# A change to a kernel

A Trainium2 kernel in raw Bass. Each change is traced through the code before it is run; then its result is given, and at the end why.

## The inputs

From the reference program:

~~~python
D_MODEL = 1024
BATCH = 1
SEQ = 256
DEPTH = 1
LRU_HEADS = 8
LRU_WIDTH = D_MODEL // 2
LRU_HEAD_DIM = LRU_WIDTH // LRU_HEADS
LRU_CONV = 4
LRU_C = 8.0
ATTN_HEADS = 8
ATTN_WIDTH = D_MODEL // 2
HEAD_DIM = ATTN_WIDTH // ATTN_HEADS
MIX_WIDTH = LRU_WIDTH + ATTN_WIDTH
IN_WIDTH = 2 * LRU_WIDTH + 3 * ATTN_WIDTH
MOBA_BLOCK = 256
MOBA_TOPK = 3
Q_CHUNK = 32
D_FF = 2816
FFN_CONV = 3
EPS = 1e-6
kernel_name = 'hybrid_rglru_moba_convffn'
_drawn_inputs = setup_inputs
def setup_inputs(seed: int = 0) -> dict:
    key = jax.random.key(seed)
    ks = jax.random.split(key, 24)
    f32 = jnp.float32
    def nrm(k, shape, scale):
        return jax.random.normal(k, shape, f32) * scale
    def gain(k, n):
        return 1.0 + 0.05 * jax.random.normal(k, (DEPTH, n), f32)
    u = jax.random.uniform(ks[11], (DEPTH, LRU_WIDTH), f32, 0.9, 0.999)
    a_base = u ** (1.0 / LRU_C)
    return {
        'x': nrm(ks[0], (BATCH, SEQ, D_MODEL), 1.0),
        'mix_norm_g': gain(ks[1], D_MODEL),
        'w_in': nrm(ks[2], (DEPTH, D_MODEL, IN_WIDTH), D_MODEL ** -0.5),
        'lru_conv_w': nrm(ks[3], (DEPTH, LRU_CONV, LRU_WIDTH), LRU_CONV ** -0.5),
        'lru_conv_b': nrm(ks[4], (DEPTH, LRU_WIDTH), 0.02),
        'lru_w_a': nrm(ks[5], (DEPTH, LRU_HEADS, LRU_HEAD_DIM, LRU_HEAD_DIM), LRU_HEAD_DIM ** -0.5),
        'lru_b_a': nrm(ks[6], (DEPTH, LRU_WIDTH), 0.02),
        'lru_w_i': nrm(ks[7], (DEPTH, LRU_HEADS, LRU_HEAD_DIM, LRU_HEAD_DIM), LRU_HEAD_DIM ** -0.5),
        'lru_b_i': nrm(ks[8], (DEPTH, LRU_WIDTH), 0.02),
        'lru_lambda': jnp.log(a_base) - jnp.log1p(-a_base),
        'q_norm_g': gain(ks[9], HEAD_DIM),
        'k_norm_g': gain(ks[10], HEAD_DIM),
        'lru_out_g': gain(ks[12], LRU_WIDTH),
        'attn_out_g': gain(ks[13], ATTN_WIDTH),
        'w_out': nrm(ks[14], (DEPTH, MIX_WIDTH, D_MODEL), MIX_WIDTH ** -0.5),
        'ffn_norm_g': gain(ks[15], D_MODEL),
        'w_up': nrm(ks[16], (DEPTH, D_MODEL, 2 * D_FF), D_MODEL ** -0.5),
        'ffn_conv_w': nrm(ks[17], (DEPTH, FFN_CONV, 2 * D_FF), FFN_CONV ** -0.5),
        'ffn_conv_b': nrm(ks[18], (DEPTH, 2 * D_FF), 0.02),
        'w_down': nrm(ks[19], (DEPTH, D_FF, D_MODEL), D_FF ** -0.5),
    }
def setup_inputs(seed=0):
    import zlib
    import numpy as np
    out = dict(_drawn_inputs(seed))
    spreads = {}
    factors = {'lru_b_a': 21.553, 'lru_b_i': 8.0, 'ffn_conv_b': 4.836}
    for name, (base, spread) in spreads.items():
        noise = np.random.default_rng([zlib.crc32(name.encode()), seed]).standard_normal(out[name].shape)
        drawn = base * np.exp(spread * noise) if base else spread * noise
        out[name] = jnp.asarray(drawn.astype(out[name].dtype))
    for name, factor in factors.items():
        out[name] = (out[name] * factor).astype(out[name].dtype)
    return out
~~~

## The kernel

This version passes the check below. Parts that the changes do not touch are left out, as marked.

~~~python
from contextlib import ExitStack
import concourse.bass as bass
from concourse import mybir
F32 = mybir.dt.float32
F32R = mybir.dt.float32r
ACT = mybir.ActivationFunctionType
ALU = mybir.AluOpType
AX_X = mybir.AxisListType.X
P = 128
HALF = P // 2
D_MODEL = 1024
SEQ = 256
LRU_WIDTH = 512
LRU_HEADS = 8
LRU_HEAD_DIM = LRU_WIDTH // LRU_HEADS
LRU_CONV = 4
LRU_C = 8.0
ATTN_WIDTH = 512
HEADS = 8
HEAD_DIM = ATTN_WIDTH // HEADS
D_FF = 2816
FFN_CONV = 3
EPS = 1e-6
KC = D_MODEL // P
TT = SEQ // P
LC = LRU_WIDTH // P
STEPS = D_FF // P
UNIT = 1024
RAW = 6
RING = 6
WARM_UP = 11
F_CUT = 384
POOL_HEADS = 4
MASKED = -3.0e38
KEYS = [P, 2 * P]
KEY_AT = [0, P]
SCORES = sum(KEYS)
U_Q, U_K, U_X, U_Y, U_V, U_O = 0, 4, 8, 12, 16, 20
VECTOR_HI = (1, 0, 2, 17, 18, 20, 19, 31)
VECTOR_AHEAD = (20, 31)
U_FFN = 28
U_SPARE = U_FFN + 2
LOOP_STEPS = 4
PASSES = (STEPS - 2) // LOOP_STEPS
LOOP_UNITS = 3 * LOOP_STEPS
LAG = 2
PEELED = LAG + LOOP_STEPS
U_LAST = U_FFN + 3 * STEPS - 1
UNITS = U_LAST + 1
DMAS = UNITS // 2
assert LRU_WIDTH == ATTN_WIDTH
assert (STEPS - 2) % LOOP_STEPS == 0 and LOOP_UNITS % RING == 0 and LOOP_UNITS == 2 * RAW and UNITS % 2 == 0
def up_units(s):
    at = U_FFN + max(3 * s - 1, 0)
    return at, at + 1
def down_unit(s):
    return U_LAST if s == STEPS - 1 else U_FFN + 3 * s + 4
CONSUMED = list(range(U_FFN))
# ... lines 59 to 61 left out
USED = {u: n + 1 for n, u in enumerate(CONSUMED)}
assert sorted(USED) == list(range(UNITS))
HI_ORDER = ((0, 2), (0, 3), (1, 0), (1, 1), (1, 2), (1, 3), (0, 4), (0, 5), (1, 4), (1, 5),
            (0, 6), (0, 7), (1, 6), (1, 7))
LO_ORDER = ((0, 2), (0, 3), (1, 0), (1, 1), (1, 2), (1, 3), (0, 4), (1, 4), (0, 5), (1, 5),
            (0, 6), (1, 6), (0, 7), (1, 7))
LO_UNITS = (1, 0)
MIX_G, CONV_W, CONV_B, B_A, B_I, LAMBDA = 0, 8, 24, 28, 32, 36
LRU_G, ATTN_G, FFN_G, Q_G, K_G = 40, 44, 48, 56, 57
FFN_W, FFN_B = 58, 58 + FFN_CONV * 2 * STEPS
N_PAR = FFN_B + 2 * STEPS
def build_layer(nc, x, stream, params, gates, out):
    with ExitStack() as ctx:
        def sb(name, shape, dt=F32):
            return ctx.enter_context(nc.sbuf_tensor(name, shape, dt))
        def sem(name):
            return ctx.enter_context(nc.semaphore(name))
        bank = [ctx.enter_context(nc.psum_tensor(f"bank{b}", [P, 512], F32)) for b in range(8)]
        raw = [sb(f"raw{r}", [P, 2 * UNIT]) for r in range(RAW)]
        w_hi = [sb(f"w_hi{r}", [P, UNIT], F32R) for r in range(RING)]
        w_lo = [sb(f"w_lo{r}", [P, UNIT], F32R) for r in range(RING)]
        x_tok = sb("x_tok", [P, TT, D_MODEL])
        h_both = sb("h_both", [P, KC, 2, SEQ], F32R)
        h_hi, h_lo = h_both[:, :, 0, :], h_both[:, :, 1, :]
# ... lines 86 to 107 left out
        def flat(t):
            return t[:, :, :].rearrange("p c t -> p (c t)")
# ... lines 110 to 120 left out
        x_norm = [flat(decay), flat(gate_i)]
# ... lines 122 to 126 left out
        eps = small[:, 0:1]
        x_ss, x_rms, x_rstd = small[:, 2:4], small[:, 4:6], small[:, 6:8]
        x_ss_first = small[:, 92:93]
        lam_u, lam_z, lam_z2, lam_s, log_c = (small[:, 8 + 4 * j:12 + 4 * j] for j in range(5))
# ... lines 131 to 139 left out
        warm_out = small[:, 1:2]
        qk_ss, qk_rms, qk_rstd = (small[:, 104 + 32 * j:136 + 32 * j].rearrange("p (g h) -> p g h", h=HEADS)
                                  for j in range(3))
        raw_landed = [sem(f"raw_landed{r}") for r in range(RAW)]
        x_rest = sem("x_rest")
        x_landed = [sem(f"x_landed{m}") for m in range(TT)]
        par_landed, gain_landed = sem("par_landed"), sem("gain_landed")
        gates_landed = sem("gates_landed")
        out_stored = sem("out_stored")
        hi_done, lo_done, unit_used = sem("hi_done"), sem("lo_done"), sem("unit_used")
        ones_done, consts = sem("ones_done"), sem("consts")
        dist_done = sem("dist_done")
        warm, x_normed = sem("warm"), [sem(f"x_normed{m}") for m in range(TT)]
        plain_done = sem("plain_done")
        x_sq, x_mean_done = sem("x_sq"), sem("x_mean_done")
        own_hi, q_scale_done, f_added = sem("own_hi"), sem("q_scale_done"), sem("f_added")
        x_rms_done, x_rec = sem("x_rms_done"), sem("x_rec")
        xT, hT_hi, hT_lo = [sem(f"xT{m}") for m in range(TT)], sem("hT_hi"), sem("hT_lo")
        conv_base, conv_done = sem("conv_base"), sem("conv_done")
        gates_done, gates_read = sem("gates_done"), sem("gates_read")
        lam_exp, log_c_done = sem("lam_exp"), sem("log_c_done")
        decay_done, a2_done, one_m_a2, root_done = sem("decay_done"), sem("a2_done"), sem("one_m_a2"), sem("root_done")
        lru_in, scan_done = sem("lru_in"), sem("scan_done")
        y_joined = sem("y_joined")
        ygate_done, y_done, y_sq_done, y_chunks = sem("ygate_done"), sem("y_done"), sem("y_sq_done"), sem("y_chunks")
# ... lines 165 to 188 left out
        def raw_unit(u):
            return raw[(u // 2) % RAW][:, UNIT * (u % 2):UNIT * (u % 2 + 1)]
        def hi_tile(u):
            return w_spare if u == U_SPARE else w_hi[u % RING]
        def by_chunk(tile):
            return tile[:, :].rearrange("p (kc n) -> p kc n", kc=KC)
        def up_bank(s, which):
            return bank[(0, 1, 6, 7)[2 * (s % 2) + which]]
        Q_ACC, K_ACC, X_ACC = bank[0:2], bank[2:4], bank[4:8]
        Y_SIDES, V_ACC = bank[2:4], bank[4:6]
        QK_T = bank[0:4]
        S_BANK, P_BANK = (*bank[0:4], *bank[0:2], *bank[4:6]), (*bank[6:8], *bank[0:2])
        OUT_T, A_ACC = bank[5], (bank[4], bank[2])
        Y_PIECES = ((0, slice(0, 512), bank[0][:, 0:512]), (0, slice(512, 1024), bank[1][:, 0:512]),
                    (1, slice(0, 512), bank[6][:, 0:512]), (1, slice(512, 1024), bank[7][:, 0:512]))
        A_PIECES = ((0, slice(0, 512), bank[2][:, 0:512]), (0, slice(512, 1024), bank[3][:, 0:512]),
                    (1, slice(0, 512), bank[4][:, 0:512]), (1, slice(512, 1024), bank[5][:, 0:512]))
        DOWN = (bank[4], bank[5], bank[2], bank[3])
        END_PIECES = ((0, slice(0, 512), DOWN[0][:, 0:512]), (0, slice(512, 1024), DOWN[1][:, 0:512]),
                      (1, slice(0, 512), DOWN[2][:, 0:512]), (1, slice(512, 768), DOWN[3][:, 0:256]),
                      (1, slice(768, 1024), bank[1][:, 0:256]))
        def hi_count(u):
            return u + 1 - sum(v <= u for v in VECTOR_HI)
        def lo_count(u):
            return LO_UNITS.index(u) + 1 if u in LO_UNITS else u + 1
        def x_at(m, kc):
            tile, at = (bank[2 + kc % 4], kc // 4) if m == 0 else (bank[6 + kc // 4], kc % 4)
            return tile[:, P * at:P * (at + 1)]
        GATE_ORDER = (0, 2, 1, 3)
        def gate_acc(g, c):
            at = SEQ * (1 - c // 2)
            return X_ACC[2 * (c % 2) + g][:, at:at + SEQ]
        def f_at(m, kc):
            return bank[((2, 3, 6, 4), (2, 3, 4, 5))[m][kc % 4]][:, P * (kc // 4):P * (kc // 4 + 1)]
        def a_at(c):
            return A_ACC[c // 2][:, SEQ * (c % 2):SEQ * (c % 2 + 1)]
        def slope(h):
            return 2.0 ** (-8.0 * (h + 1) / HEADS)
        def at_pass(it, per, value):
            return value if it is None else it * per + value
        block = ctx.enter_context(nc.Block())
        @block.sync
        def _(sp):
            x_t = x[0].rearrange("(m p) d -> m p d", p=P)
            sp.dma_start(x_tok[:, 0, :], x_t[0]).then_inc(x_landed[0], 16)
            sp.dma_start(raw[0][:, :], stream[0]).then_inc(raw_landed[0], 16)
            sp.dma_start(x_tok[:, 1, 0:512], x_t[1][:, 0:512]).then_inc(x_landed[1], 16)
            sp.dma_start(x_tok[:, 1, 512:1024], x_t[1][:, 512:1024]).then_inc(x_rest, 16)
            sp.dma_start(par[:, :], params).then_inc(par_landed, 16)
            for n in range(1, RAW):
                sp.dma_start(raw[n][:, :], stream[n]).then_inc(raw_landed[n], 16)
            sp.wait_ge(unit_used, 2)
            def reload(n, units_split):
                sp.wait_ge(lo_done, units_split)
                if isinstance(n, int):
                    src = stream[n]
                else:
                    src = stream[bass.ds(n, 1)].rearrange("one p c -> (one p) c")
                return src
# ... lines 248 to 255 left out
            for i, (m, cols, _) in enumerate(END_PIECES):
                sp.wait_ge(final, i + 1)
                sp.dma_start(out_t[m][:, cols], x_tok[:, m, cols]).then_inc(out_stored, 16)
            sp.wait_ge(out_stored, 16 * len(END_PIECES))
        @block.gpsimd
        def _(pool):
# ... lines 262 to 279 left out
            for h in range(POOL_HEADS):
                pool.wait_ge(row_rec_done, h // 2 + 1)
                for m in range(TT):
                    part = probs[h][:, KEY_AT[m]:KEY_AT[m] + KEYS[m]]
                    pool.tensor_scalar(part, part, row_rec[:, h, m:m + 1], None, ALU.mult).then_inc(probs_scaled, 1)
        @block.scalar
        def _(act):
            def hi(u, it=None):
                act.wait_ge(raw_landed[(u // 2) % RAW], at_pass(it, 16, 16 * (u // 2 // RAW + 1)))
                if u >= RING and u != U_SPARE:
                    act.wait_ge(unit_used, at_pass(it, LOOP_UNITS, USED[u - RING]))
                act.activation(hi_tile(u)[:, :], raw_unit(u), ACT.Copy).then_inc(hi_done, 1)
            def his(*units):
                for u in units:
                    hi(u)
            act.wait_ge(consts, 1)
            act.activation(warm_out, eps, ACT.Sqrt).then_inc(warm, 1)
            def x_square(m, cols, landed, total):
                act.wait_ge(landed, 16)
                act.activation(flat(ygate)[:, cols], x_tok[:, m, cols], ACT.Square,
                               accum_out=total).then_inc(x_sq, 1)
            def x_root(m, bias):
                act.wait_ge(x_sq, 2 * m + 1)
                act.activation(x_rms[:, m:m + 1], x_ss[:, m:m + 1], ACT.Sqrt, bias=bias,
                               scale=1.0 / D_MODEL).then_inc(x_rms_done, 1)
            def x_scale(m):
                act.wait_ge(x_rec, m + 1)
                act.activation(x_norm[m][:, 0:F_CUT], x_tok[:, m, 0:F_CUT], ACT.Copy,
                               scale=x_rstd[:, m:m + 1]).then_inc(x_normed[m], 1)
            def x_ready(m, kc):
                act.wait_ge(xT[m], kc % 4 + 1 if m == 0 else kc // 4 + 1)
            def plain(kc):
                x_ready(0, kc)
                act.activation(h_plain[:, kc, 0:P], x_at(0, kc), ACT.Copy,
                               scale=mix_g[:, kc:kc + 1]).then_inc(plain_done, 1)
            def h_part(m, kc):
                x_ready(m, kc)
                if m == 0 and kc >= 6:
                    act.wait_ge(hT_lo, LO_ORDER.index((0, kc - 4)) + 1)
                act.activation(h_hi[:, kc, P * m:P * (m + 1)], x_at(m, kc), ACT.Copy,
                               scale=mix_g[:, kc:kc + 1]).then_inc(hT_hi, 1)
            def plain_hi(kc):
                act.wait_ge(plain_done, 2)
                act.activation(h_hi[:, kc, 0:P], h_plain[:, kc, 0:P], ACT.Copy).then_inc(hT_hi, 1)
            x_square(0, slice(512, 1024), x_landed[0], x_ss[:, 0:1])
            act.wait_ge(x_mean_done, 1)
            x_root(0, x_mean[:, 0:1])
            x_scale(0)
            act.wait_ge(gain_landed, 16)
            plain(0)
            plain(1)
            h_part(0, 2)
            h_part(0, 3)
            x_square(1, slice(0, 512), x_landed[1], x_ss_first)
            x_square(1, slice(512, 1024), x_rest, x_ss[:, 1:2])
            act.wait_ge(x_mean_done, 2)
            x_root(1, x_mean[:, 1:2])
            x_scale(1)
            for at in HI_ORDER[2:14]:
                h_part(*at)
            plain_hi(0)
            plain_hi(1)
            his(3)
            his(4, 5, 6, 7, 8)
            act.wait_ge(par_landed, 16)
            def squares(g, acc, last_unit):
                act.wait_ge(unit_used, last_unit + 1)
                if g >= 1:
                    act.wait_ge(qk_sum, g)
                act.activation(sq_tok, acc[:, :], ACT.Square).then_inc(qk_sq, 1)
            def roots(g):
                act.wait_ge(qk_sum, g + TT)
                act.activation(qk_rms[:, g:g + TT, :], qk_ss[:, g:g + TT, :], ACT.Sqrt, bias=eps,
                               scale=1.0 / HEAD_DIM).then_inc(qk_rms_done, 1)
            def conv_first(c):
                act.wait_ge(unit_used, U_X + c + 1)
                w3 = CONV_W + (LRU_CONV - 1) * LC + c
                act.activation(xc[:, c, :], X_ACC[c][:, 0:SEQ], ACT.Identity, bias=par[:, CONV_B + c:CONV_B + c + 1],
                               scale=par[:, w3:w3 + 1]).then_inc(conv_base, 1)
            def exps(h):
                act.wait_ge(shifted, h + 1)
                for m in range(TT):
                    part = slice(KEY_AT[m], KEY_AT[m] + KEYS[m])
                    act.activation(probs[h][:, part], probs[h][:, part], ACT.Exp, scale=-1.0,
                                   bias=neg_max[:, h, m:m + 1],
                                   accum_out=row_sum[:, h, m:m + 1]).then_inc(probs_done, 1)
            def p_out(h):
                act.wait_ge(pT, h + 1)
                act.activation(p_T[:, h, :], P_BANK[h % 4][:, 0:SCORES], ACT.Copy).then_inc(pT_read, 1)
            squares(0, Q_ACC[0], U_K - 1)
            squares(1, Q_ACC[1], U_K - 1)
# ... lines 371 to 379 left out
            for c in range(LC):
                act.wait_ge(qkT, c + 1)
                act.activation(q_T[:, c, :], QK_T[c][:, 0:SEQ], ACT.Copy, scale=q_scale[:, c:c + 1])
                act.activation(k_T[:, c, :], QK_T[c][:, SEQ:2 * SEQ], ACT.Copy,
                               scale=par[:, K_G:K_G + 1]).then_inc(qkT_read, 1)
            his(14)
            act.activation(lam_z, par[:, LAMBDA:LAMBDA + LC], ACT.Abs).then_inc(lam_exp, 1)
            conv_first(2)
            act.wait_ge(lam_exp, 1)
            act.activation(lam_u, lam_z, ACT.Exp, scale=-1.0).then_inc(lam_exp, 1)
            exps(0)
            exps(1)
# ... lines 392 to 404 left out
            for c in range(LC):
                act.activation(decay[:, c, :], gate_r[:, c, :], ACT.Exp, scale=log_c[:, c:c + 1])
                act.activation(tanh_a[:, c, :], gate_r[:, c, :], ACT.Tanh,
                               scale=log_c[:, c:c + 1]).then_inc(decay_done, 1)
                p_out(c)
            act.wait_ge(decay_done, LC)
# ... lines 411 to 413 left out
            act.wait_ge(one_m_a2, 1)
            act.activation(flat(tanh_a), flat(tanh_a), ACT.Sqrt, scale=-1.0).then_inc(root_done, 1)
            for j in range(2):
                act.wait_ge(y_joined, 2 * j + 2)
# ... lines 418 to 421 left out
            def y_to_hi(c):
                act.activation(mix_hi[:, c, :], ygate[:, c, :], ACT.Copy,
                               scale=par[:, LRU_G + c:LRU_G + c + 1]).then_inc(y_hi, 1)
            def v_out(m):
                if m == 0:
                    act.wait_ge(v_half, 1)
                else:
                    act.wait_ge(unit_used, U_O)
                act.activation(v_tok[:, m, :], V_ACC[m][:, :], ACT.Copy).then_inc(v_ready, 1)
            v_out(0)
            his(21)
# ... lines 433 to 444 left out
            for c in range(LC):
                act.activation(mix_hi[:, LC + c, :], a_at(c), ACT.Copy,
                               scale=par[:, ATTN_G + c:ATTN_G + c + 1]).then_inc(a_hi, 1)
            his(24, 25, 26)
            act.activation(warm_out, eps, ACT.Sqrt).then_inc(warm, 1)
            act.wait_ge(out_T, 1)
            for n in range(2 * TT):
# ... lines 452 to 454 left out
            act.wait_ge(out_summed, 2 * TT)
            act.activation(out_rms, out_ss, ACT.Sqrt, bias=eps, scale=1.0 / LRU_WIDTH).then_inc(out_rms_done, 1)
            his(27)
            def f_square(i):
                m, cols, _ = A_PIECES[i]
                act.wait_ge(x2_done, i + 1)
                if i:
                    act.wait_ge(f_sq, i)
                act.activation(sq_tok[:, 0:cols.stop - cols.start], x_tok[:, m, cols], ACT.Square,
                               accum_out=f_ss[:, i:i + 1]).then_inc(f_sq, 1)
            def f_norm(m):
                last = 2 * m + 1
                act.wait_ge(f_added, m + 1)
                act.wait_ge(f_sq, last + 1)
                act.activation(f_rms[:, m:m + 1], f_ss[:, last:last + 1], ACT.Sqrt, bias=f_sum[:, m:m + 1],
                               scale=1.0 / D_MODEL).then_inc(f_rms_done, 1)
                act.wait_ge(f_rec, m + 1)
                act.activation(x_norm[m][:, 0:F_CUT], x_tok[:, m, 0:F_CUT], ACT.Copy,
                               scale=f_rstd[:, m:m + 1]).then_inc(f_normed, 1)
            def f_part(m, kc):
                tok = slice(P * m, P * (m + 1))
                act.wait_ge(fT, 4 * m + kc % 4 + 1)
                if kc >= 4:
                    act.wait_ge(fT_lo, KC * m + kc - 4 + 1)
                act.activation(h_hi[:, kc, tok], f_at(m, kc), ACT.Copy,
                               scale=par[:, FFN_G + kc:FFN_G + kc + 1]).then_inc(fT_hi, 1)
            his(U_FFN, U_FFN + 1, U_SPARE)
            f_square(0)
# ... lines 483 to 491 left out
            def ffn_cross(s, which, it=None):
                act.wait_ge(unit_used, at_pass(it, LOOP_UNITS, USED[up_units(s)[which]]))
                act.activation(cross[which][s % 2], up_bank(s, which)[:, SEQ:2 * SEQ], ACT.Copy).then_inc(cross_out, 1)
            def ffn_base(s, which, it=None):
                act.wait_ge((joined_g, joined_v)[which], at_pass(it, LOOP_STEPS, s + 1))
                if s >= 2:
                    act.wait_ge(prod_done, at_pass(it, LOOP_STEPS, s - 1))
                col = at_pass(it, LOOP_STEPS, s + which * STEPS)
                act.activation((conv_g, conv_v)[which][s % 2], joined[which][s % 2], ACT.Identity,
                               bias=par[:, bass.ds(col + FFN_B, 1)],
                               scale=par[:, bass.ds(col + (FFN_W + 4 * STEPS), 1)]).then_inc(up_base, 1)
            def ffn_gelu(s, it=None):
                act.wait_ge(conv_g_done, at_pass(it, LOOP_STEPS, s + 1))
                act.activation(gelu_g[s % 2], conv_g[s % 2], ACT.Gelu_apprx_tanh).then_inc(gelu_done, 1)
            def ffn_act_hi(s, it=None):
                act.wait_ge(prod_done, at_pass(it, LOOP_STEPS, s + 1))
                if s >= 2:
                    act.wait_ge(unit_used, at_pass(it, LOOP_UNITS, USED[down_unit(s - 2)]))
                act.activation(act_hi[:, s % 2, :], prod[s % 2], ACT.Copy).then_inc(act_hi_done, 1)
            def ffn_step(t, it=None):
                g, v = up_units(t)
# ... lines 513 to 522 left out
                ffn_gelu(t - 1, it)
            act.activation(warm_out, eps, ACT.Gelu_apprx_tanh).then_inc(warm, 1)
            his(down_unit(0))
            ffn_cross(0, 0)
# ... lines 527 to 547 left out
        def _(dve):
            links = [0]
            def link(ins):
                links[0] += 1
                ins.then_inc(chain, 1)
                dve.wait_ge(chain, links[0])
            def hi(u):
                dve.wait_ge(raw_landed[(u // 2) % RAW], 16 * (u // 2 // RAW + 1))
                if u >= RING:
                    dve.wait_ge(unit_used, u - RING + 1)
                dve.tensor_copy(w_hi[u % RING][:, :], raw_unit(u)).then_inc(own_hi, 1)
            def lo(u, it=None):
                if u in VECTOR_HI:
                    if u >= RING and u not in VECTOR_AHEAD:
                        hi(u)
                    dve.wait_ge(own_hi, VECTOR_HI.index(u) + 1)
                else:
                    dve.wait_ge(hi_done, at_pass(it, LOOP_UNITS, hi_count(u)))
                if u == U_SPARE:
                    dve.wait_ge(unit_used, USED[u - RING])
                dve.tensor_tensor(w_lo[u % RING][:, :], raw_unit(u), hi_tile(u)[:, :].bitcast(F32),
                                  ALU.subtract).then_inc(lo_done, 1)
            def los(*units):
                for u in units:
                    lo(u)
            def x_reciprocal(m):
                dve.wait_ge(x_rms_done, m + 1)
                dve.reciprocal(x_rstd[:, m:m + 1], x_rms[:, m:m + 1]).then_inc(x_rec, 1)
            def x_scale(m):
                dve.wait_ge(x_rec, m + 1)
                dve.tensor_scalar(x_norm[m][:, F_CUT:D_MODEL], x_tok[:, m, F_CUT:D_MODEL], x_rstd[:, m:m + 1], None,
                                  ALU.mult).then_inc(x_normed[m], 1)
            def x_square(m):
                dve.wait_ge(x_landed[m], 16)
                half = x_tok[:, m, 0:512]
                link(dve.tensor_tensor_reduce(flat(tanh_a)[:, 0:512], half, half, 1.0, 0.0, ALU.mult,
                                              ALU.add, x_part))
                dve.tensor_scalar(x_mean[:, 0:1], x_part, 1.0 / D_MODEL, EPS, ALU.mult, ALU.add).then_inc(x_mean_done, 1)
            def h_part(m, kc):
                done = HI_ORDER.index((m, kc)) + 1
                dve.wait_ge(hT_hi, done if m == 0 else HI_ORDER.index((1, 4 * (kc // 4) + 3)) + 1)
                tok = slice(P * m, P * (m + 1))
                dve.scalar_tensor_tensor(h_lo[:, kc, tok], x_at(m, kc), mix_g[:, kc:kc + 1],
                                         h_hi[:, kc, tok].bitcast(F32), ALU.mult, ALU.subtract).then_inc(hT_lo, 1)
            def plain_lo(kc):
                dve.wait_ge(hT_hi, len(HI_ORDER) + kc + 1)
                dve.tensor_tensor(h_lo[:, kc, 0:P], h_plain[:, kc, 0:P], h_hi[:, kc, 0:P].bitcast(F32),
                                  ALU.subtract).then_inc(hT_lo, 1)
            dve.memset(ones[:, :], 1.0).then_inc(ones_done, 1)
            x_square(0)
            x_reciprocal(0)
            x_scale(0)
            hi(1)
            los(1)
            dve.wait_ge(x_sq, 2)
            dve.tensor_scalar(x_mean[:, 1:2], x_ss_first, 1.0 / D_MODEL, EPS, ALU.mult, ALU.add).then_inc(x_mean_done, 1)
            h_part(0, 2)
            h_part(0, 3)
            x_reciprocal(1)
            x_scale(1)
            hi(0)
            hi(2)
            los(0)
            for at in LO_ORDER[2:6]:
                h_part(*at)
            los(2)
            for at in LO_ORDER[6:10]:
                h_part(*at)
            los(3)
            for at in LO_ORDER[10:14]:
                h_part(*at)
            plain_lo(0)
# ... lines 620 to 624 left out
            def head_sums(g):
                dve.wait_ge(qk_sq, g + 1)
                dve.tensor_reduce(qk_ss[:, g, :], sq_tok.rearrange("p (h d) -> p h d", h=HEADS), AX_X,
                                  ALU.add).then_inc(qk_sum, 1)
            def head_norms(g, acc):
                dve.wait_ge(qk_rms_done, g // TT + 1)
                link(dve.reciprocal(qk_rstd[:, g:g + TT, :], qk_rms[:, g:g + TT, :]))
                for m in range(TT):
                    dve.tensor_tensor(qk_tok[:, g + m, :].rearrange("p (h d) -> p h d", h=HEADS),
                                      acc[m][:, :].rearrange("p (h d) -> p h d", h=HEADS),
                                      qk_rstd[:, g + m, :].unsqueeze(2).to_broadcast([P, HEADS, HEAD_DIM]),
                                      ALU.mult).then_inc(qk_norm, 1)
            def conv_rest(c):
                dve.wait_ge(conv_base, c + 1)
                for back in range(1, LRU_CONV):
                    col = CONV_W + (LRU_CONV - 1 - back) * LC + c
                    tap = dve.scalar_tensor_tensor(xc[:, c, back:SEQ], X_ACC[c][:, 0:SEQ - back],
                                                   par[:, col:col + 1], xc[:, c, back:SEQ], ALU.mult, ALU.add)
                    if back < LRU_CONV - 1:
                        link(tap)
                tap.then_inc(conv_done, 1)
            def shift(h):
                dve.wait_ge(scores, h + 1)
                if h == 0:
                    dve.wait_ge(dist_done, 1)
                for m in range(TT):
                    part = slice(KEY_AT[m], KEY_AT[m] + KEYS[m])
                    ins = dve.tensor_tensor_reduce(probs[h][:, part], S_BANK[h][:, part],
                                                   neg_dist[:, 2 * P - KEYS[m]:2 * P], -slope(h), 3.4e38, ALU.add,
                                                   ALU.min, neg_max[:, h, m:m + 1])
                ins.then_inc(shifted, 1)
            def row_reciprocals(h):
                dve.wait_ge(probs_done, TT * (h + 2))
                dve.reciprocal(row_rec[:, h:h + 2, :], row_sum[:, h:h + 2, :]).then_inc(row_rec_done, 1)
            def row_scale(h):
                dve.wait_ge(probs_done, TT * (h + 1))
                link(dve.reciprocal(row_rec[:, h, :], row_sum[:, h, :]))
                for m in range(TT):
                    part = probs[h][:, KEY_AT[m]:KEY_AT[m] + KEYS[m]]
                    dve.tensor_scalar(part, part, row_rec[:, h, m:m + 1], None, ALU.mult).then_inc(vector_scaled, 1)
            def y_join(c):
                dve.wait_ge(unit_used, U_Y + c + 1)
                dve.tensor_reduce(ygate[:, c, :], Y_SIDES[c % 2][:, :].rearrange("p (b t) -> p t b", b=2), AX_X,
                                  ALU.add).then_inc(y_joined, 1)
# ... lines 669 to 731 left out
            def y_to_lo(c):
                dve.wait_ge(y_hi, c + 1)
                dve.scalar_tensor_tensor(mix_lo[:, c, :], ygate[:, c, :], par[:, LRU_G + c:LRU_G + c + 1],
                                         mix_hi[:, c, :].bitcast(F32), ALU.mult, ALU.subtract).then_inc(mix_ready, 1)
            def chunk_sums(pairs, sums, sq, done):
                link(dve.tensor_tensor(pairs, sq[:, 0:512], sq[:, 512:1024], ALU.add))
                dve.tensor_tensor(sums, pairs[:, 0:SEQ], pairs[:, SEQ:2 * SEQ], ALU.add).then_inc(done, 1)
# ... lines 739 to 757 left out
            def y_add(i):
                m, cols, acc = Y_PIECES[i]
                if i == len(Y_PIECES) - 1:
                    dve.wait_ge(unit_used, U_O + LC)
                else:
                    dve.wait_ge(wy_done, i + 1)
                dve.scalar_tensor_tensor(x_tok[:, m, cols], acc, y_rstd[:, m:m + 1], x_tok[:, m, cols],
                                         ALU.mult, ALU.add).then_inc(y_added, 1)
# ... lines 766 to 769 left out
            def f_add(i):
                m, cols, acc = A_PIECES[i]
                if i == len(A_PIECES) - 1:
                    dve.wait_ge(unit_used, U_FFN)
                else:
                    dve.wait_ge(wout_done, i + 1)
                dve.scalar_tensor_tensor(x_tok[:, m, cols], acc, a_rstd[:, m:m + 1], x_tok[:, m, cols],
                                         ALU.mult, ALU.add).then_inc(x2_done, 1)
            def f_mean(i):
                m = A_PIECES[i][0]
                dve.wait_ge(f_sq, i + 1)
                dve.tensor_scalar(f_sum[:, m:m + 1], f_ss[:, i:i + 1], 1.0 / D_MODEL, EPS, ALU.mult,
                                  ALU.add).then_inc(f_added, 1)
            def f_norm(m):
                dve.wait_ge(f_rms_done, m + 1)
                dve.reciprocal(f_rstd[:, m:m + 1], f_rms[:, m:m + 1]).then_inc(f_rec, 1)
                dve.wait_ge(f_rec, m + 1)
                dve.tensor_scalar(x_norm[m][:, F_CUT:D_MODEL], x_tok[:, m, F_CUT:D_MODEL], f_rstd[:, m:m + 1], None,
                                  ALU.mult).then_inc(f_normed, 1)
            def f_part(m, kc):
                tok = slice(P * m, P * (m + 1))
                dve.wait_ge(fT_hi, KC * m + kc + 1)
                dve.scalar_tensor_tensor(h_lo[:, kc, tok], f_at(m, kc), par[:, FFN_G + kc:FFN_G + kc + 1],
                                         h_hi[:, kc, tok].bitcast(F32), ALU.mult, ALU.subtract).then_inc(fT_lo, 1)
# ... lines 794 to 809 left out
            def ffn_join(s, which, it=None):
                dve.wait_ge(cross_out, at_pass(it, 2 * LOOP_STEPS, 2 * s + which + 1))
                dve.tensor_tensor(joined[which][s % 2], up_bank(s, which)[:, 0:SEQ], cross[which][s % 2],
                                  ALU.add).then_inc((joined_g, joined_v)[which], 1)
            def ffn_taps(s, which, tapped, done, it=None):
                dve.wait_ge(up_base, at_pass(it, 2 * LOOP_STEPS, 2 * s + which + 1))
                acc, col = (conv_g, conv_v)[which][s % 2], at_pass(it, LOOP_STEPS, s + which * STEPS)
                dve.scalar_tensor_tensor(acc[:, 1:SEQ], joined[which][s % 2][:, 0:SEQ - 1],
                                         par[:, bass.ds(col + (FFN_W + 2 * STEPS), 1)], acc[:, 1:SEQ],
                                         ALU.mult, ALU.add).then_inc(tapped, 1)
                dve.wait_ge(tapped, at_pass(it, LOOP_STEPS, s + 1))
                dve.scalar_tensor_tensor(acc[:, 2:SEQ], joined[which][s % 2][:, 0:SEQ - 2],
                                         par[:, bass.ds(col + FFN_W, 1)], acc[:, 2:SEQ],
                                         ALU.mult, ALU.add).then_inc(done, 1)
            def ffn_prod(s, it=None):
                count = at_pass(it, LOOP_STEPS, s + 1)
                dve.wait_ge(gelu_done, count)
                dve.wait_ge(conv_v_done, count)
                dve.tensor_tensor(prod[s % 2], gelu_g[s % 2], conv_v[s % 2], ALU.mult).then_inc(prod_done, 1)
            def ffn_act_lo(s, it=None):
                dve.wait_ge(act_hi_done, at_pass(it, LOOP_STEPS, s + 1))
                dve.tensor_tensor(act_lo[:, s % 2, :], prod[s % 2], act_hi[:, s % 2, :].bitcast(F32),
                                  ALU.subtract).then_inc(act_ready, 1)
            def ffn_step(t, it=None):
                g, v = up_units(t)
                if t > LAG:
                    lo(down_unit(t - LAG), it)
                    lo(g, it)
                ffn_join(t - 1, 0, it)
                lo(v, it)
                ffn_join(t - 1, 1, it)
                ffn_taps(t - 1, 0, tap_g, conv_g_done, it)
                ffn_act_lo(t - 2, it)
                ffn_taps(t - 1, 1, tap_v, conv_v_done, it)
                ffn_prod(t - 1, it)
# ... lines 845 to 868 left out
            for i, (m, cols, acc) in enumerate(END_PIECES):
                dve.wait_ge(down_done, i + 1)
                if i == len(END_PIECES) - 1:
                    dve.wait_ge(last_added, 1)
                dve.tensor_tensor(x_tok[:, m, cols], x_tok[:, m, cols], acc, ALU.add).then_inc(final, 1)
        @block.tensor
        def _(pe):
            def three(acc, lhs_hi, lhs_lo, rhs_hi, rhs_lo, first, last, lo_ready=None, resumed=False):
                pe.matmul(acc, lhs_hi, rhs_hi, start=first, stop=False, skip_group_check=resumed)
                pe.matmul(acc, lhs_hi, rhs_lo, start=False, stop=False, skip_group_check=resumed)
                if lo_ready is not None:
                    pe.wait_ge(*lo_ready)
                return pe.matmul(acc, lhs_lo, rhs_hi, start=False, stop=last, skip_group_check=resumed)
            def split(u, it=None):
                pe.wait_ge(lo_done, at_pass(it, LOOP_UNITS, lo_count(u)))
            def cols_unit(u, acc, it=None, h_ready=None):
                split(u, it)
                whi, wlo = by_chunk(w_hi[u % RING]), by_chunk(w_lo[u % RING])
                for kc in range(KC):
                    if h_ready is not None:
                        pe.wait_ge(h_ready, KC + kc + 1)
                    ins = three(acc, whi[:, kc, :], wlo[:, kc, :], h_hi[:, kc, :], h_lo[:, kc, :],
                                kc == 0, kc == KC - 1)
                ins.then_inc(unit_used, 1)
            def rows_product(u, kc, m, banks):
                cols, tok = slice(512 * (kc % 2), 512 * (kc % 2 + 1)), slice(P * m, P * (m + 1))
                return three(banks[m][:, :], h_hi[:, kc, tok], h_lo[:, kc, tok],
                             w_hi[u % RING][:, cols], w_lo[u % RING][:, cols], kc == 0, kc == KC - 1)
            def first_product(m, kc):
                u, cols, tok = kc // 2, slice(512 * (kc % 2), 512 * (kc % 2 + 1)), slice(P * m, P * (m + 1))
                pe.wait_ge(own_hi, VECTOR_HI.index(u) + 1)
                pe.wait_ge(hT_hi, HI_ORDER.index((m, kc)) + 1)
                pe.matmul(Q_ACC[m][:, :], h_hi[:, kc, tok], w_hi[u][:, cols], start=False, stop=False)
                split(u)
                pe.matmul(Q_ACC[m][:, :], h_hi[:, kc, tok], w_lo[u][:, cols], start=False, stop=False)
                pe.wait_ge(hT_lo, LO_ORDER.index((m, kc)) + 1)
                return pe.matmul(Q_ACC[m][:, :], h_lo[:, kc, tok], w_hi[u][:, cols], start=False, stop=False)
            def rows_unit(u, first_unit, banks):
                split(u)
                for kc in (2 * (u - first_unit), 2 * (u - first_unit) + 1):
                    for m in range(TT):
                        ins = rows_product(u, kc, m, banks)
                ins.then_inc(unit_used, 1)
            def q_plain(kc):
                pe.wait_ge(raw_landed[0], 16)
                pe.wait_ge(plain_done, kc + 1)
                return pe.matmul(Q_ACC[0][:, :], h_plain[:, kc, 0:P],
                                 raw_unit(0)[:, 512 * kc:512 * (kc + 1)], start=kc == 0, stop=False)
            def q_part(m, kc, h_part, w_part, first=False, last=False):
                cols, tok, at = slice(512 * (kc % 2), 512 * (kc % 2 + 1)), slice(P * m, P * (m + 1)), kc // 2
                return pe.matmul(Q_ACC[m][:, :], h_part[:, kc, tok], w_part[at][:, cols], start=first, stop=last)
            def q_by_kind(parts):
                for m, kc in parts:
                    u = U_Q + kc // 2
                    if u in VECTOR_HI:
                        pe.wait_ge(own_hi, VECTOR_HI.index(u) + 1)
                    else:
                        pe.wait_ge(hi_done, hi_count(u))
                    pe.wait_ge(hT_hi, HI_ORDER.index((m, kc)) + 1)
                    q_part(m, kc, h_hi, w_hi, first=(m, kc) == (1, 0))
                for m, kc in sorted(parts, key=lambda at: lo_count(U_Q + at[1] // 2)):
                    split(U_Q + kc // 2)
                    q_part(m, kc, h_hi, w_lo)
                for m, kc in sorted(parts, key=LO_ORDER.index):
                    pe.wait_ge(hT_lo, LO_ORDER.index((m, kc)) + 1)
                    ins = q_part(m, kc, h_lo, w_hi, last=kc == KC - 1)
                return ins
            def down_like(u, banks, m, n, lhs_hi, lhs_lo, first, last, lo_ready):
                tok = slice(P * m, P * (m + 1))
                return three(banks[2 * m + n][:, :], lhs_hi[:, tok], lhs_lo[:, tok],
                             w_hi[u % RING][:, 512 * n:512 * (n + 1)], w_lo[u % RING][:, 512 * n:512 * (n + 1)],
                             first, last, lo_ready, 2 * m + n == 3)
            def warm_up(products, tile):
                for _ in range(products):
                    pe.matmul(tile[:, 0:P], ones[:, :], ones[:, :], start=True, stop=True)
            pe.wait_ge(ones_done, 1)
            warm_up(WARM_UP, bank[0])
            pe.wait_ge(consts, 2)
            def transpose_x(m):
                pe.wait_ge(x_normed[m], 2)
                for group in (((0, 4), (1, 5), (2, 6), (3, 7)), (range(0, 4), range(4, 8)))[m]:
                    for kc in group:
                        ins = pe.transpose(x_at(m, kc), x_norm[m][:, P * kc:P * (kc + 1)], ident[:, :])
                    ins.then_inc(xT[m], 1)
            transpose_x(0)
            q_plain(0)
            q_plain(1)
            first_product(0, 2)
            first_product(0, 3)
            transpose_x(1)
            q_by_kind(((1, 0), (1, 1), (1, 2), (1, 3))).then_inc(unit_used, 2)
            for u in (2, 3):
                q_by_kind(((0, 2 * u), (0, 2 * u + 1), (1, 2 * u), (1, 2 * u + 1))).then_inc(unit_used, 1)
            pe.wait_ge(hT_lo, len(LO_ORDER) + 2)
            def transpose_qk(c):
                for g in range(2 * TT):
                    ins = pe.transpose(QK_T[c][:, P * g:P * (g + 1)], qk_tok[:, g, P * c:P * (c + 1)], ident[:, :])
                ins.then_inc(qkT, 1)
            def score_part(h, m):
                c, rows_h = h // 2, slice(HEAD_DIM * (h % 2), HEAD_DIM * (h % 2 + 1))
                return pe.matmul(S_BANK[h][:, KEY_AT[m]:KEY_AT[m] + KEYS[m]],
                                 q_T[rows_h, c, P * m:P * (m + 1)], k_T[rows_h, c, 0:KEYS[m]],
                                 start=True, stop=True)
            def score_pair(h):
                if h == 0:
                    pe.wait_ge(qkT_read, LC)
                elif h == 4:
                    pe.wait_ge(shifted, 2)
                elif h == 6:
                    pe.wait_ge(gates_read, 2)
                for m in range(TT):
                    for j in range(2):
                        ins = score_part(h + j, m)
                        if m == TT - 1:
                            ins.then_inc(scores, 1)
# ... lines 984 to 998 left out
            def gates_product(c):
                pe.wait_ge(conv_done, LC)
                even, odd = slice(0, HALF), slice(HALF, P)
                for g, rows, cols in ((0, even, even), (1, odd, even), (1, even, odd), (0, odd, odd)):
                    ins = pe.matmul(gate_acc(g, c)[cols, :], w_gate[rows, g, c, rows], xc[rows, c, :], start=True,
                                    stop=True)
                ins.then_inc(gates_done, 1)
# ... lines 1006 to 1067 left out
            def out_sums():
                pe.wait_ge(y_chunks, 1)
                pe.wait_ge(a_chunks, 1)
                for n, squares in enumerate((y_sq_sum, a_sq_sum)):
                    for m in range(TT):
                        at = P * (TT * n + m)
                        ins = pe.transpose(OUT_T[:, at:at + P], squares[:, P * m:P * (m + 1)], ident[:, :])
                ins.then_inc(out_T, 1)
            def out_piece(u, piece, first, last):
                kc, (m, cols, acc) = u - U_O, piece
                tok = slice(P * m, P * (m + 1))
                pe.wait_ge(mix_ready, kc + 1)
                return three(acc, mix_hi[:, kc, tok], mix_lo[:, kc, tok], w_hi[u % RING][:, cols],
                             w_lo[u % RING][:, cols], kc == first, kc == last)
            def y_piece(u, i):
                return out_piece(u, Y_PIECES[i], 0, LC - 1)
            def a_piece(u, i):
                return out_piece(u, A_PIECES[i], LC, KC - 1)
            def attend(h, m):
                half, v_head = slice(HEAD_DIM * (h % 2), HEAD_DIM * (h % 2 + 1)), slice(HEAD_DIM * h, HEAD_DIM * (h + 1))
                queries, at = slice(P * m, SEQ), KEY_AT[m] if m == 0 else 2 * P
                return pe.matmul(a_at(h // 2)[half, queries], v_tok[:, m, v_head], p_T[:, h, at:at + SEQ - P * m],
                                 start=m == 0 and h // 2 % 2 == 0, stop=m == TT - 1, skip_group_check=True)
# ... lines 1091 to 1122 left out
            def transpose_f(m):
                pe.wait_ge(f_normed, 2 * m + 2)
                for group in ((0, 4), (1, 5), (2, 6), (3, 7)):
                    if group == (3, 7):
                        pe.wait_ge(x2_done, 3 if m == 0 else 4)
                    for k in group:
                        ins = pe.transpose(f_at(m, k), x_norm[m][:, P * k:P * (k + 1)], ident[:, :])
                    ins.then_inc(fT, 1)
# ... lines 1131 to 1155 left out
                def high(kc):
                    pe.wait_ge(fT_lo, KC * m + kc + 1)
                    pe.matmul(out, whi[:, kc, :], h_both[:, kc, :, tok], start=m == 0 and kc == 0, stop=False,
                              skip_group_check=True)
                return high
            def early_low(s, which):
                u = up_units(s)[which]
                wlo, acc = by_chunk(w_lo[u % RING]), up_bank(s, which)
                split(u)
                for kc in range(KC):
                    ins = pe.matmul(acc[:, 0:SEQ], wlo[:, kc, :], h_hi[:, kc, :], start=False, stop=kc == KC - 1,
                                    skip_group_check=True)
                ins.then_inc(unit_used, 1)
# ... lines 1169 to 1196 left out
            def up_high(s, which, it=None):
                u = up_units(s)[which]
                if s >= 2:
                    pe.wait_ge((joined_g, joined_v)[which], at_pass(it, LOOP_STEPS, s - 1))
                pe.wait_ge(hi_done, at_pass(it, LOOP_UNITS, hi_count(u)))
                whi, acc = by_chunk(w_hi[u % RING]), up_bank(s, which)
                for kc in range(KC):
                    pe.matmul(acc[:, :], whi[:, kc, :], h_both[:, kc, :, :].rearrange("p b t -> p (b t)"),
                              start=kc == 0, stop=False)
            def up_low(s, which, it=None):
                u = up_units(s)[which]
                wlo, acc = by_chunk(w_lo[u % RING]), up_bank(s, which)
                split(u, it)
                for kc in range(KC):
                    ins = pe.matmul(acc[:, 0:SEQ], wlo[:, kc, :], h_hi[:, kc, :], start=False, stop=kc == KC - 1)
                ins.then_inc(unit_used, 1)
            def ffn_up(s, it=None):
                up_high(s, 0, it)
                up_high(s, 1, it)
                up_low(s, 0, it)
                up_low(s, 1, it)
            def ffn_up_last(s, it):
                for which in range(2):
                    up_high(s, which, it)
                    up_low(s, which, it)
            def ffn_down(s, it=None):
                u = down_unit(s)
                split(u, it)
                pe.wait_ge(act_ready, at_pass(it, LOOP_STEPS, s + 1))
                for m in range(TT):
                    for n in range(2):
                        ins = down_like(u, DOWN, m, n, act_hi[:, s % 2, :], act_lo[:, s % 2, :],
                                        s == 0, 2 * m + n == 3, None)
                ins.then_inc(unit_used, 1)
            def ffn_end():
                def product(i, s, first=False):
                    m, cols, acc = END_PIECES[i]
                    tok, u = slice(P * m, P * (m + 1)), down_unit(s)
                    return three(acc, act_hi[:, s % 2, tok], act_lo[:, s % 2, tok], w_hi[u % RING][:, cols],
                                 w_lo[u % RING][:, cols], first, s == STEPS - 1,
                                 (act_ready, STEPS) if s == STEPS - 1 else None, i == 3)
# ... lines 1238 to 1265 left out
    def by_channels(w, col, width, n):
        part = w[:, col:col + width].reshape(KC, P, n, P)
        return part.transpose(2, 1, 0, 3).reshape(n, P, UNIT)
    def by_rows(w, n):
        per = UNIT // w.shape[1]
        return w.reshape(n, per, P, w.shape[1]).transpose(0, 2, 1, 3).reshape(n, P, UNIT)
# ... lines 1272 to 1299 left out
def kernel(**inputs):
# ... lines 1301 to 1306 left out
    for name, a in lay_out({k: _np.asarray(a) for k, a in inputs.items()}, _np).items():
        a = _np.ascontiguousarray(a)
        arrays[f"in_{name}_dram"] = a
        args.append(nc.dram_tensor(f"in_{name}_dram", a.shape, _mybir.dt.from_np(a.dtype), kind="ExternalInput").ap())
    args.append(nc.dram_tensor("out_0_dram", (1, SEQ, D_MODEL), _mybir.dt.float32, kind="ExternalOutput").ap())
# ... lines 1312 to 1315 left out
~~~

## The check

Each version is built for the chip and then run in the instruction-level simulator with its race detector on. The run must end, and the outputs must be finite and agree with the reference within bounds. A version can fail by a data race, a semaphore race, a deadlock, NaN or inf, wrong values, a read of memory that it has not written, or a refusal by the build. The simulator fills memory that was never written with NaN and refuses most reads of bytes that still belong to an earlier tile.

## Change 1, to the kernel above

~~~diff
--- before.py
+++ after.py
@@ -38,6 +38,7 @@
 U_Q, U_K, U_X, U_Y, U_V, U_O = 0, 4, 8, 12, 16, 20
 VECTOR_HI = (1, 0, 2, 17, 18, 20, 19, 31)
 VECTOR_AHEAD = (20, 31)
+X_CUT = 192
 U_FFN = 28
 U_SPARE = U_FFN + 2
 LOOP_STEPS = 4
@@ -302,9 +303,9 @@
                 act.wait_ge(x_sq, 2 * m + 1)
                 act.activation(x_rms[:, m:m + 1], x_ss[:, m:m + 1], ACT.Sqrt, bias=bias,
                                scale=1.0 / D_MODEL).then_inc(x_rms_done, 1)
-            def x_scale(m):
+            def x_scale(m, cols):
                 act.wait_ge(x_rec, m + 1)
-                act.activation(x_norm[m][:, 0:F_CUT], x_tok[:, m, 0:F_CUT], ACT.Copy,
+                act.activation(x_norm[m][:, cols], x_tok[:, m, cols], ACT.Copy,
                                scale=x_rstd[:, m:m + 1]).then_inc(x_normed[m], 1)
             def x_ready(m, kc):
                 act.wait_ge(xT[m], kc % 4 + 1 if m == 0 else kc // 4 + 1)
@@ -324,7 +325,7 @@
             x_square(0, slice(512, 1024), x_landed[0], x_ss[:, 0:1])
             act.wait_ge(x_mean_done, 1)
             x_root(0, x_mean[:, 0:1])
-            x_scale(0)
+            x_scale(0, slice(0, F_CUT))
             act.wait_ge(gain_landed, 16)
             plain(0)
             plain(1)
@@ -334,7 +335,8 @@
             x_square(1, slice(512, 1024), x_rest, x_ss[:, 1:2])
             act.wait_ge(x_mean_done, 2)
             x_root(1, x_mean[:, 1:2])
-            x_scale(1)
+            x_scale(1, slice(0, X_CUT))
+            x_scale(1, slice(512, 512 + X_CUT))
             for at in HI_ORDER[2:14]:
                 h_part(*at)
             plain_hi(0)
@@ -573,9 +575,9 @@
             def x_reciprocal(m):
                 dve.wait_ge(x_rms_done, m + 1)
                 dve.reciprocal(x_rstd[:, m:m + 1], x_rms[:, m:m + 1]).then_inc(x_rec, 1)
-            def x_scale(m):
+            def x_scale(m, cols):
                 dve.wait_ge(x_rec, m + 1)
-                dve.tensor_scalar(x_norm[m][:, F_CUT:D_MODEL], x_tok[:, m, F_CUT:D_MODEL], x_rstd[:, m:m + 1], None,
+                dve.tensor_scalar(x_norm[m][:, cols], x_tok[:, m, cols], x_rstd[:, m:m + 1], None,
                                   ALU.mult).then_inc(x_normed[m], 1)
             def x_square(m):
                 dve.wait_ge(x_landed[m], 16)
@@ -596,7 +598,7 @@
             dve.memset(ones[:, :], 1.0).then_inc(ones_done, 1)
             x_square(0)
             x_reciprocal(0)
-            x_scale(0)
+            x_scale(0, slice(F_CUT, D_MODEL))
             hi(1)
             los(1)
             dve.wait_ge(x_sq, 2)
@@ -604,7 +606,8 @@
             h_part(0, 2)
             h_part(0, 3)
             x_reciprocal(1)
-            x_scale(1)
+            x_scale(1, slice(X_CUT, 512))
+            x_scale(1, slice(512 + X_CUT, D_MODEL))
             hi(0)
             hi(2)
             los(0)
@@ -901,8 +904,10 @@
                 pe.matmul(Q_ACC[m][:, :], h_hi[:, kc, tok], w_hi[u][:, cols], start=False, stop=False)
                 split(u)
                 pe.matmul(Q_ACC[m][:, :], h_hi[:, kc, tok], w_lo[u][:, cols], start=False, stop=False)
+            def first_low(m, kc):
+                u, cols, tok = kc // 2, slice(512 * (kc % 2), 512 * (kc % 2 + 1)), slice(P * m, P * (m + 1))
                 pe.wait_ge(hT_lo, LO_ORDER.index((m, kc)) + 1)
-                return pe.matmul(Q_ACC[m][:, :], h_lo[:, kc, tok], w_hi[u][:, cols], start=False, stop=False)
+                pe.matmul(Q_ACC[m][:, :], h_lo[:, kc, tok], w_hi[u][:, cols], start=False, stop=False)
             def rows_unit(u, first_unit, banks):
                 split(u)
                 for kc in (2 * (u - first_unit), 2 * (u - first_unit) + 1):
@@ -946,7 +951,9 @@
             pe.wait_ge(consts, 2)
             def transpose_x(m):
                 pe.wait_ge(x_normed[m], 2)
-                for group in (((0, 4), (1, 5), (2, 6), (3, 7)), (range(0, 4), range(4, 8)))[m]:
+                for n, group in enumerate((((0, 4), (1, 5), (2, 6), (3, 7)), (range(0, 4), range(4, 8)))[m]):
+                    if m == 1 and n == 1:
+                        pe.wait_ge(x_normed[m], 4)
                     for kc in group:
                         ins = pe.transpose(x_at(m, kc), x_norm[m][:, P * kc:P * (kc + 1)], ident[:, :])
                     ins.then_inc(xT[m], 1)
@@ -954,8 +961,10 @@
             q_plain(0)
             q_plain(1)
             first_product(0, 2)
+            first_low(0, 2)
             first_product(0, 3)
             transpose_x(1)
+            first_low(0, 3)
             q_by_kind(((1, 0), (1, 1), (1, 2), (1, 3))).then_inc(unit_used, 2)
             for u in (2, 3):
                 q_by_kind(((0, 2 * u), (0, 2 * u + 1), (1, 2 * u), (1, 2 * u + 1))).then_inc(unit_used, 1)
~~~

### Trace

1. The hunks in the diff's order.
   - `X_CUT = 192` is a new module constant.
   - ACT's `x_scale(m, cols)` takes its columns as an argument. It touches `x_norm[m]`, `x_tok` and `x_normed[m]`.
   - ACT's call for m=0 passes `slice(0, F_CUT)`.
   - ACT's single call for m=1 becomes two: columns 0:192 and 512:704.
   - The vector engine's `x_scale(m, cols)` is changed in the same way. Its m=0 call passes 384:1024, and its m=1 call becomes two: 192:512 and 704:1024.
   - `first_product` loses its third matmul, which becomes `first_low(m, kc)` with the `hT_lo` wait.
   - `transpose_x` gains a wait for `x_normed[1]` at 4 before its second group.
   - `first_low(0, 2)` follows `first_product(0, 2)`, and `first_low(0, 3)` moves after `transpose_x(1)`.

2. Names and column coverage. `X_CUT` is defined at module level before `build_layer` uses it.
   For m=0 the calls cover 0:384 and 384:1024, as before. For m=1 they are 0:192, 192:512, 512:704 and 704:1024. These are disjoint and cover 0:1024.
   The float32 offsets 192, 512 and 704 are whole elements, so they are aligned as the Trainium skill's SBUF page asks (operand start alignment). All four operands are SBUF tiles, with a [P,1] scalar from `x_rstd`, which both engines already take. Coverage closes here.

3. `transpose_x(0)`. The increments on `x_normed[0]` are one from ACT (0:384) and one from the vector engine (384:1024), two in all.
   `pe.wait_ge(x_normed[m], 2)` can pass only with both, and the `m == 1 and n == 1` test is false throughout. It behaves as before.

4. `transpose_x(1)`, first group `range(0, 4)`, reads `x_norm[1]` columns 0:512. Those come from ACT's 0:192 and the vector engine's 192:512.
   The wait is still `pe.wait_ge(x_normed[m], 2)`. `x_normed[1]` now receives four increments:
   - A1: ACT, 0:192
   - A2: ACT, 512:704
   - V1: vector, 192:512
   - V2: vector, 704:1024

   Within one engine the queue is FIFO, so A1 precedes A2 and V1 precedes V2. The question is whether the value 2 can mean anything other than A1 and V1.

5. What orders A2 against V1. A2 is issued right after A1. Both wait only for `act.wait_ge(x_rec, m + 1)`, that is `x_rec >= 2`, which `x_reciprocal(1)` raises before V1 starts.
   V1 waits for the same value of `x_rec` and nothing else. Nothing makes A2 wait for V1. Nothing makes V2 wait for A1 either: V2 stands directly behind V1 and also needs only `x_rec >= 2`.
   Possible orders therefore include A1, A2, V1, V2 and V1, V2, A1, A2. In the first, the count is 2 while columns 192:512 may be unwritten. In the second, it is 2 while 0:192 may be unwritten.
   The transposes for kc 1 to 3 (128:512) or kc 0 and 1 (0:256) would then read bytes that no wait orders. The suspicion holds: different pairs of increments can meet this wait.

6. Whether some earlier PE instruction closes it. Before `transpose_x(1)`, PE runs `first_product(0, 3)`, whose waits are on `own_hi`, `hT_hi` and `lo_done`.
   The `own_hi` wait is `VECTOR_HI.index(1) + 1 = 1`, from `hi(1)`, and the `lo_done` wait is `lo_count(1) = 1`, from `los(1)`. On the vector queue both come before `x_reciprocal(1)`.
   `hT_hi` at 2 is raised by ACT's `h_part(0, 3)`, before `x_square(1, ...)`. No wait there covers V1 or A1, so the wait on 2 stands alone.

7. How it plays out on the ordinary schedule. V1 has 320 fp32 columns and the engine can reach a two-port mode on SBUF operands. By the Trainium skill's VectorE cycle table that is about 58 + 160 cycles at 0.96 GHz, some 230 ns. V2 is then done near 450 ns.
   A1 has 192 elements on ACT: about 224 + 192 cycles at 1.2 GHz, some 350 ns. The two lie close together, so the pair that meets 2 is likely V1 with A1 in the modelled run. The data would then be correct in that run, and the fault is the ambiguous wait itself. On another timing it can be a read of unwritten bytes of `x_norm[1]`.

8. Second group `range(4, 8)` waits for `x_normed[1]` at 4. Four increments exist in total, so 4 means all of them. Columns 512:1024 are fully written, and this wait closes.

9. `first_low(0, 2)`: `LO_ORDER.index((0, 2)) + 1 = 1`. It issues the same matmul in the same place as before.
   `first_low(0, 3)` waits for `hT_lo >= 2`, raised by the vector engine's `h_part(0, 3)`. That comes before `x_reciprocal(1)`, so it needs nothing that PE gives after `transpose_x(1)`. There is no cycle.

10. PSUM around the moved matmul. `transpose_x(1)` writes `x_at(1, kc)`, banks 6 and 7. `first_low(0, 3)` adds to `Q_ACC[0]`, bank 0.
    A transpose clears bits only in its own bank, as the Trainium skill's PSUM page gives the zero region, so the open sum in bank 0 survives. The moved matmul has `start=False` and comes before every later product on bank 0.
    `w_hi[1]` is released only by `then_inc(unit_used, 2)` after `q_by_kind`, which follows `first_low(0, 3)`. That closes the reuse.

11. Readers of `xT[1]`. ACT waits for `kc // 4 + 1`, and PE still increments once per group, 1 then 2. Nothing else printed reads `x_normed`, so no other count is shifted.

12. Weighing. The certain fault is the first wait of `transpose_x(1)`: value 2 of four increments from two engines with no order between A2 and V1, or between V2 and A1. It exists on every schedule as an ambiguous wait. The unordered read of `x_norm[1]` follows from it, so it ranks second, and wrong values, which come only on some timings, rank behind that. The forecast is a report of a semaphore race at the wait on `x_normed[1]`.

Verdict before the run: it fails with a semaphore race (chance of passing: 6 in 100).

### Result

The version failed with a semaphore race.

~~~text
SemaphoreRace: PE (I-1715) waits for semaphore $121 x_normed1 >= 2, which can be met by DVE (I-927) (incremented it to 1), DVE (I-929) (incremented it to 2) and also by Activation (I-225) (incremented it to 3), Activation (I-227) (incremented it to 4): on hardware the wait may pass after either.
~~~

## Trying a fix

Step 5 found this fault: DVE I-927 and I-929 are its V1 and V2, Activation I-225 and I-227 its A1 and A2, on `x_normed1`. The repair gives columns 512:1024 their own semaphore, so neither engine has to wait for the other.

~~~diff
--- before.py
+++ after.py
@@ -151,5 +151,5 @@
         ones_done, consts = sem("ones_done"), sem("consts")
         dist_done = sem("dist_done")
-        warm, x_normed = sem("warm"), [sem(f"x_normed{m}") for m in range(TT)]
+        warm, x_normed = sem("warm"), [sem(f"x_normed{m}") for m in range(TT + 1)]
         plain_done = sem("plain_done")
         x_sq, x_mean_done = sem("x_sq"), sem("x_mean_done")
@@ -304,8 +304,8 @@
                 act.activation(x_rms[:, m:m + 1], x_ss[:, m:m + 1], ACT.Sqrt, bias=bias,
                                scale=1.0 / D_MODEL).then_inc(x_rms_done, 1)
-            def x_scale(m, cols):
+            def x_scale(m, cols, part=0):
                 act.wait_ge(x_rec, m + 1)
                 act.activation(x_norm[m][:, cols], x_tok[:, m, cols], ACT.Copy,
-                               scale=x_rstd[:, m:m + 1]).then_inc(x_normed[m], 1)
+                               scale=x_rstd[:, m:m + 1]).then_inc(x_normed[m + part], 1)
             def x_ready(m, kc):
                 act.wait_ge(xT[m], kc % 4 + 1 if m == 0 else kc // 4 + 1)
@@ -337,5 +337,5 @@
             x_root(1, x_mean[:, 1:2])
             x_scale(1, slice(0, X_CUT))
-            x_scale(1, slice(512, 512 + X_CUT))
+            x_scale(1, slice(512, 512 + X_CUT), 1)
             for at in HI_ORDER[2:14]:
                 h_part(*at)
@@ -576,8 +576,8 @@
                 dve.wait_ge(x_rms_done, m + 1)
                 dve.reciprocal(x_rstd[:, m:m + 1], x_rms[:, m:m + 1]).then_inc(x_rec, 1)
-            def x_scale(m, cols):
+            def x_scale(m, cols, part=0):
                 dve.wait_ge(x_rec, m + 1)
                 dve.tensor_scalar(x_norm[m][:, cols], x_tok[:, m, cols], x_rstd[:, m:m + 1], None,
-                                  ALU.mult).then_inc(x_normed[m], 1)
+                                  ALU.mult).then_inc(x_normed[m + part], 1)
             def x_square(m):
                 dve.wait_ge(x_landed[m], 16)
@@ -608,5 +608,5 @@
             x_reciprocal(1)
             x_scale(1, slice(X_CUT, 512))
-            x_scale(1, slice(512 + X_CUT, D_MODEL))
+            x_scale(1, slice(512 + X_CUT, D_MODEL), 1)
             hi(0)
             hi(2)
@@ -954,5 +954,5 @@
                 for n, group in enumerate((((0, 4), (1, 5), (2, 6), (3, 7)), (range(0, 4), range(4, 8)))[m]):
                     if m == 1 and n == 1:
-                        pe.wait_ge(x_normed[m], 4)
+                        pe.wait_ge(x_normed[m + 1], 2)
                     for kc in group:
                         ins = pe.transpose(x_at(m, kc), x_norm[m][:, P * kc:P * (kc + 1)], ident[:, :])
~~~

Each of the three semaphores now gets exactly two increments, one per engine, and each wait asks for both. Columns 0:512 and 512:1024 are therefore complete before their transposes. The new risks are one more semaphore, with the total partly hidden by left-out lines, and a left-out user of `x_normed`, which is unlikely. The moved `first_low(0, 3)` has waits that are raised earlier and an accumulation bank that the transposes do not touch, so a pass is likely. Chance of passing: 92 in 100.

The patched version passed the check.

The pass confirms that the report is gone and that no further fault shows in the check; the patched version was not run on a chip. The patch cures the fault: each wait now asks for every increment of its semaphore. Nothing of the change is given up: the transposes of 0:512 still need not wait for 512:1024. The price is one more semaphore. The hunks were run only together.

## Why change 1 failed

For a wait for at least a count, where every increment is 1 as here, an increment left uncounted is safe only if it is ordered after the wait or after the increments that were counted; second increments ordered only behind their own engine's first are neither. Before the change, one increment per engine, two in all, made the wait ask for everything. Engines run in parallel, ordered only through semaphores, so a chip could transpose unwritten columns (not run).

The trace in hindsight. Step 5 decided it: its order "V1, V2, A1, A2" is exactly the order of increments in the message.

Step 7 is false where it says "the pair that meets 2 is likely V1 with A1": in the run DVE made both first increments. "The data would then be correct in that run" rests on that pair and falls with it. The cycle sums recount to about 227 ns for V1, 454 ns for both DVE calls and 347 ns for A1, which did not predict the order.

Step 12's second fault, the unordered read of `x_norm[1]`, goes with the same repair. The patched version keeps the moved `first_low(0, 3)` and passed, so the conclusions of steps 9 and 10 are borne out, for the simulator only.

To carry over. When more than one engine increments a semaphore, each time by 1, check every wait below the full count: it names no particular writers unless each uncounted increment is ordered after the wait or after the counted increments. Where that order is missing, add it, or give each group of writes its own semaphore, waited at its full count.
